# A change to a kernel

A Trainium2 kernel in raw Bass. Each change is traced through the code before it is run; then its result is given, and at the end why.

## The inputs

From the reference program:

~~~python
D_MODEL = 1024
BATCH = 1
SEQ = 256
DEPTH = 1
CHUNK = 64
HGRN_HEADS = 4
HGRN_DK = 128
HGRN_DV = 128
HGRN_WIDTH = HGRN_HEADS * HGRN_DK
HGRN_VWIDTH = HGRN_HEADS * HGRN_DV
HGRN_BLOCK = 16
HGRN_F_MIN = 1e-30
MLA_HEADS = 4
MLA_Q_RANK = 256
MLA_KV_RANK = 128
MLA_NOPE = 128
MLA_ROPE = 64
MLA_V = 128
MLA_QK = MLA_NOPE + MLA_ROPE
ROPE_THETA = 10000.0
Q_BLOCK = 128
MASK_VALUE = -1e30
S5_GROUPS = 32
S5_GROUP_CH = 16
S5_STATE = 64
S5_WIDTH = S5_GROUPS * S5_GROUP_CH
S5_DT_MIN = 0.001
S5_DT_MAX = 0.1
LRU_WIDTH = 512
LRU_BLOCKS = 8
LRU_BLOCK_W = LRU_WIDTH // LRU_BLOCKS
LRU_CONV = 4
LRU_C = 8.0
N_BRANCH = 4
BRANCH_WIDTH = 512
N_EXPERTS = 32
TOP_K = 4
EXPERT_FF = 1024
SWIGLU_ALPHA = 1.702
SWIGLU_LIMIT = 7.0
EXPERT_BLOCK = 256
DEEPNORM_ALPHA = (2.0 * DEPTH) ** 0.25
DEEPNORM_BETA = (8.0 * DEPTH) ** -0.25
LN_EPS = 1e-5
RMS_EPS = 1e-6
D_IN = sum(IN_SPLITS)
IN_OFFSETS = tuple(int(v) for v in np.cumsum(IN_SPLITS)[:-1])
~~~

The reference program's inputs, by name, type and shape:

~~~text
x: float32 [1, 256, 1024]
positions: int32 [1, 256]
w_in: float32 [1, 1024, 8128]
b_gate: float32 [1, 4, 1024]
hgrn_lb_logits: float32 [1, 512]
hgrn_norm_w: float32 [1, 512]
mla_q_norm_w: float32 [1, 256]
mla_wq_b: float32 [1, 256, 768]
mla_kv_norm_w: float32 [1, 128]
mla_wkv_b: float32 [1, 128, 1024]
s5_a_re: float32 [1, 32, 64]
s5_a_im: float32 [1, 32, 64]
s5_log_dt: float32 [1, 32]
s5_b_re: float32 [1, 32, 64, 16]
s5_b_im: float32 [1, 32, 64, 16]
s5_c_re: float32 [1, 32, 16, 64]
s5_c_im: float32 [1, 32, 16, 64]
s5_d: float32 [1, 32, 16]
s5_w_glu: float32 [1, 512, 512]
s5_b_glu: float32 [1, 512]
lru_conv_w: float32 [1, 4, 512]
lru_conv_b: float32 [1, 512]
lru_wa: float32 [1, 8, 64, 64]
lru_ba: float32 [1, 512]
lru_wx: float32 [1, 8, 64, 64]
lru_bx: float32 [1, 512]
lru_a_param: float32 [1, 512]
w_branch: float32 [1, 4, 512, 1024]
w_out: float32 [1, 1024, 1024]
ln1_w: float32 [1, 1024]
ln1_b: float32 [1, 1024]
ln2_w: float32 [1, 1024]
ln2_b: float32 [1, 1024]
router_w: float32 [1, 1024, 32]
router_b: float32 [1, 32]
moe_w1: float32 [1, 32, 1024, 2048]
moe_b1: float32 [1, 32, 2048]
moe_w2: float32 [1, 32, 1024, 1024]
moe_b2: float32 [1, 32, 1024]
~~~

## The kernel

This version passes the check below. Parts that the changes do not touch are left out, as marked.

~~~python
from contextlib import ExitStack
import numpy as np
import concourse.bass as bass
from concourse import mybir
ALU = mybir.AluOpType
ACT = mybir.ActivationFunctionType
F32 = mybir.dt.float32
I32 = mybir.dt.int32
U32 = mybir.dt.uint32
X = mybir.AxisListType.X
P = 128
SEQ = 256
D = 1024
KD = D // P
TH = SEQ // P
HEADS = 4
# ... lines 17 to 28 left out
NE = 32
TOPK = 4
FF = 1024
CAP = 64
NITEM = SEQ * TOPK // CAP
ALPHA = 2.0 ** 0.25
LN_EPS, RMS_EPS = 1e-5, 1e-6
F_MIN = 1e-30
LIMIT, SWA = 7.0, 1.702
# ... lines 38 to 65 left out
    s += [("wo", i) for i in range(4)]
    return s
COL = {"lx": LX, "lg": LG, "su": SU, "cq": CQ, "ckv": CKV, "gl": GL, "hf": HF, "hq": HQ, "hi": HI, "hg": HG}
STREAM = weight_stream()
PROJ = [c for c in STREAM if c[0] in COL]
NPAIR = NE // 2
AHEAD = NPAIR // 2
# ... lines 73 to 78 stand in the diff
            return ctx.enter_context(nc.sbuf_tensor(name, shape, dt))
        def sem(name):
            return ctx.enter_context(nc.semaphore(name))
        banks = ctx.enter_context(nc.psum_tensor("banks", [P, 8, 512], F32))
        bank = [banks[:, i, :] for i in range(8)]
        ring = sb("ring", [P, R2S * SLOT])
        merge_gate = ring[:, R1 * SLOT:].rearrange("p (c t) -> p c t", t=SEQ)
        ident = sb("ident", [P, P])
        ones = sb("ones", [P, P])
# ... lines 88 to 95 left out
        iota = sb("iota", [P, SEQ])
        vec = sb("vec", [P, NVEC])
        small = sb("small", [P, 512])
        acc = sb("acc", [P, KD, SEQ])
        yT = sb("yT", [P, NBR, HEADS, SEQ])
        xT = sb("xT", [P, KD, SEQ])
        ARENA = 16912
        arena = sb("arena", [P, ARENA])
        def at(off, *shape):
            n = int(np.prod(shape))
            assert off + n <= ARENA, (off, shape, ARENA)
            v = arena[:, off:off + n]
            if len(shape) == 1:
                return v
            names = "abcd"[:len(shape)]
            return v.rearrange(f"p ({' '.join(names)}) -> p {' '.join(names)}", **dict(zip(names[1:], shape[1:])))
        class At:
            def __init__(self, base):
                self.o = base
            def __call__(self, *shape):
                v = at(self.o, *shape)
# ... lines 117 to 130 left out
        xr = [at(1024, 2, SEQ), at(2048, 2, SEQ)]
        xi = [at(1536, 2, SEQ), at(2560, 2, SEQ)]
        zr, zi = at(3072, 2, SEQ), at(3584, 2, SEQ)
# ... lines 134 to 179 left out
        m = At(0)
        ALT = 5
        alt = [yT[:, 0:2].rearrange("p a b c -> p (a b c)"), yT[:, 2:4].rearrange("p a b c -> p (a b c)"),
               acc[:, :, :].rearrange("p a b -> p (a b)"), xT[:, :, :].rearrange("p a b -> p (a b)")]
        alt.append(at(4 * D, 2 * D))
        h_tok = m(2, D)
        y_acc = m(2, D)
# ... lines 187 to 199 stand in the diff
        wfull, rank = m(2, NE + 1), m(2, NE + 1)
# ... lines 201 to 207 stand in the diff
        rw = m(KD, NE)
        item_off = m(NITEM)
        item_ef = m(NITEM)
        cand = m(3, 96)
        top_i = sb("top_i", [P, 2, 8], U32)
        item_e = sb("item_e", [1, 32], I32)
        x_res = y_acc
        landed = [sem(f"landed{i}") for i in range(R2S)]
        alt_landed = [sem(f"alt_landed{i}") for i in range(ALT)]
        names = """chunk_used const_ready iota_ready iota_read x_in vec_in dt_in s5_in lru_in pos_in xT_psum xT_vec vec_psum vec_ready
            dt_rows dt_exp s5_small s5_mag s5_theta s5_trig0 exp_ready prep_psum prep_evac f_ready trig_ready bu_psum bu_free x_ready x_used
            y_evac gelu_ready glu_psum glu_gate yC_ready proj_evac xc_ready gate_psum gate_act absa_ready expa_ready sp_ready
# ... lines 220 to 228 stand in the diff
            return vec[:, VR[name] + i:VR[name] + i + n]
        slot_of = {c: i % R1 for i, c in enumerate(STREAM)}
        uses = [0] * R2S
        need = {}
        for i, c in enumerate(STREAM):
            uses[i % R1] += 1
            need[c] = 16 * uses[i % R1]
# ... lines 236 to 244 left out
        def chunk_source(c):
            if c[0] in COL:
                lo = COL[c[0]] + CW * c[1]
                w = 192 if c[0] == "ckv" else CW
                return (KD, w), w_in[:, :, lo:lo + w]
# ... lines 250 to 263 left out
        def expert_slot(c, odd=0):
            if odd and c < ALT:
                return alt[c]
            return slot(c, SLOT) if c < 8 else slot(c, 2, D)
        def landed_of(c, odd=0):
            return alt_landed[c] if odd and c < ALT else landed[c]
        def landed_count(c, n, odd):
            if c >= ALT:
                return (n + 1) * 16 + 16 * uses[c]
            if odd:
# ... lines 274 to 276 left out
        def _(sp):
# ... lines 278 to 293 left out
            for c in range(ALT):
                if c == 0:
                    sp.wait_ge(S["chunk_used"], len(STREAM))
                elif c == 3:
                    sp.wait_ge(S["logit_psum"], 1)
# ... lines 299 to 301 left out
            def load(e, odd, c, passes):
                sp.wait_ge(S["expert_chunk_used"], (passes - 1) * R2S + c + 1)
                sp.dma_start(expert_slot(c, odd), expert_source(e, c)).then_inc(landed_of(c, odd), 16)
            def first_chunks(n, odd):
                for c in range(ALT):
                    load(n + 2, odd, c, n + 1)
            def other_chunks(n, odd):
                for c in range(ALT, R2S):
                    load(n + 1, 1 - odd, c, n + 1)
            with sp.Fori(0, AHEAD) as p:
                for odd in range(2):
                    first_chunks(p * 2 + odd, odd)
                    other_chunks(p * 2 + odd, odd)
            with sp.Fori(AHEAD, NPAIR - 1) as p:
                for odd in range(2):
# ... lines 317 to 319 left out
            sp.wait_ge(S["expert_chunk_used"], (NE - 1) * R2S + ALT)
            sp.dma_start(ln_w, A["ln2_w"].to_broadcast([P, D])).then_inc(S["ln2_in"], 16)
            sp.dma_start(ln_b, A["ln2_b"].to_broadcast([P, D])).then_inc(S["ln2_in"], 16)
            sp.wait_ge(S["items_ready"], 1)
            n_items = sp.value_load(item_e[0:1, NITEM:NITEM + 1], min_val=0, max_val=NITEM)
            with sp.If(n_items > 0):
                with sp.Fori(0, n_items) as j:
                    e = sp.value_load(item_e[0:1, bass.ds(j, 1)], min_val=0, max_val=NE - 1)
                    for c in range(R2S):
                        sp.wait_ge(S["expert_chunk_used"], (j + NE - 1) * R2S + c + 1)
                        sp.dma_start(expert_slot(c), expert_source(e, c)).then_inc(landed[c], 16)
            for half in range(2):
                sp.wait_ge(S["out_ready"], half + 1)
                sp.dma_start(out[0][half * P:half * P + P, :], y_acc[:, half, :]).then_inc(S["out_sent"], 16)
            sp.wait_ge(S["out_sent"], 32)
        @block.gpsimd
        def _(pool):
            g = [0]
            def link(ins):
                g[0] += 1
                ins.then_inc(S["g_chain"], 1)
                pool.wait_ge(S["g_chain"], g[0])
            link(nc.gpsimd.memset(ident[:, :], 0.0))
            link(nc.gpsimd.affine_select(out=ident[:, :], in_=ident[:, :], compare_op=ALU.not_equal, fill=1.0,
                                         base=0, pattern=[[-1, P]], channel_multiplier=1))
            nc.gpsimd.memset(ones[:, :], 1.0).then_inc(S["const_ready"], 1)
# ... lines 346 to 348 left out
            nc.gpsimd.iota(iota_i[:, :], pattern=[[1, SEQ]], base=0, channel_multiplier=0).then_inc(S["iota_ready"], 1)
# ... lines 350 to 352 left out
            link(nc.gpsimd.affine_select(out=blockmask[:, :], in_=blockmask[:, :], compare_op=ALU.is_ge, fill=0.0,
                                         base=0, pattern=[[-16, 8]], channel_multiplier=1))
            link(nc.gpsimd.affine_select(out=blockmask[:, :], in_=blockmask[:, :], compare_op=ALU.is_ge, fill=0.0,
                                         base=15, pattern=[[16, 8]], channel_multiplier=-1))
            link(nc.gpsimd.memset(headmask[:, :], 1.0))
            link(nc.gpsimd.affine_select(out=headmask[:, :], in_=headmask[:, :], compare_op=ALU.is_ge, fill=0.0,
                                         base=0, pattern=[[-32, HEADS]], channel_multiplier=1))
            link(nc.gpsimd.affine_select(out=headmask[:, :], in_=headmask[:, :], compare_op=ALU.is_ge, fill=0.0,
                                         base=31, pattern=[[32, HEADS]], channel_multiplier=-1))
            link(nc.gpsimd.memset(earlier[:, :], 1.0))
            nc.gpsimd.affine_select(out=earlier[:, :], in_=earlier[:, :], compare_op=ALU.is_gt, fill=0.0,
                                    base=0, pattern=[[1, P]], channel_multiplier=-1).then_inc(S["const_ready"], 1)
            pool.wait_ge(S["x_used"], 8)
            pool.wait_ge(S["x_ready"], 8)
            for i in range(2):
                nc.gpsimd.memset(prod[i], 0.0).then_inc(S["prod_clear"], 1)
# ... lines 369 to 380 left out
        def _(act):
            ac = [0]
            def link(ins):
                ac[0] += 1
                ins.then_inc(S["a_chain"], 1)
                act.wait_ge(S["a_chain"], ac[0])
# ... lines 387 to 404 left out
            def evac_gate(n):
                b = projected(("gl", n))
                for j in range(2):
                    ins = nc.scalar.activation(merge_gate[:, 2 * n + j, :], b[:, j * SEQ:(j + 1) * SEQ], ACT.Sigmoid,
                                               bias=v_("bgate", 2 * n + j))
# ... lines 410 to 435 left out
            for i in range(2):
                b = projected(("su", i))
                nc.scalar.activation(su[:, 2 * i:2 * i + 2, :].rearrange("p a b -> p (a b)"), b[:, :], ACT.Copy).then_inc(S["proj_evac"], 1)
            for i in range(4):
                act.wait_ge(S["gate_psum"], i + 1)
                nc.scalar.activation(lr_r[:, i, :], bank[3 + i][:, 0:SEQ], ACT.Sigmoid, bias=v_("ba", i)).then_inc(S["gate_act"], 1)
                nc.scalar.activation(lr_i[:, i, :], bank[3 + i][:, SEQ:], ACT.Sigmoid, bias=v_("bx", i)).then_inc(S["gate_act"], 1)
# ... lines 443 to 446 left out
            nc.scalar.activation(cq_s.rearrange("p a b -> p (a b)"), b[:, :], ACT.Copy).then_inc(S["proj_evac"], 1)
            for i in range(4):
                act.wait_ge(S["prep_psum"], i + 1)
                dst = (bT[:, 0], bT[:, 1], cT[:, 0], cT[:, 1])[i]
                nc.scalar.activation(dst.rearrange("p a b -> p (a b)"), bank[3 + i][:, :], ACT.Copy, scale=-1.0 if i == 3 else 1.0)\
                    .then_inc(S["prep_evac"], 1)
            def trig(q):
# ... lines 454 to 456 left out
                nc.scalar.activation(c, c, ACT.Sin, scale=-TWO_PI_LOW, bias=half_pi[:, 0:1]).then_inc(S["trig_ready"], 1)
# ... lines 458 to 474 left out
            def root(v, nth):
                act.wait_ge(S["rs_req"], nth)
                nc.scalar.activation(v, v, ACT.Sqrt).then_inc(S["rs_ready"], 1)
# ... lines 478 to 485 left out
            nc.scalar.activation(ckv, b[:, 0:SEQ], ACT.Copy).then_inc(S["proj_evac"], 1)
            evac_decay(0)
            root(rst.rearrange("p a b -> p (a b)"), 1)
            for i in range(4):
# ... lines 490 to 493 left out
                nc.scalar.activation(yT[:, 2, i, :], bank[5 + i // 2][:, (i % 2) * SEQ:(i % 2 + 1) * SEQ], ACT.Sigmoid, bias=v_("bglu", i))\
# ... lines 495 to 498 left out
            for n in range(6):
# ... lines 500 to 503 left out
                dst = (qn[:, 0:2], qn[:, 2:4], kn[:, 0:2], kn[:, 2:4], vv[:, 0], vv[:, 1])[n]
                if n < 4:
                    dst = dst.rearrange("p a b -> p (a b)")
                nc.scalar.activation(dst, bank[(6, 7, 5, 6, 7, 5)[n]][:, :], ACT.Copy).then_inc(S["mla_evac"], 1)
# ... lines 508 to 512 left out
            for n in range(8 + 2):
                if n < 8:
# ... lines 515 to 518 left out
                    nc.scalar.activation(probs[n % 2][:, 0:nk], bank[3 + n % 2][:, 0:nk], ACT.Exp, bias=small[:, 192 + n:193 + n], scale=SM,
                                         accum_out=small[:, 200 + n:201 + n]).then_inc(S["sexp_ready"], 1)
                if n >= 1 and n - 1 < 8:
# ... lines 522 to 524 left out
                    nc.scalar.activation(probsT[i % 2][:, 0:nk, :].rearrange("p a b -> p (a b)"), bank[5 + i % 2][:, 0:nk * P], ACT.Copy).then_inc(S["pT_ready"], 1)
                if n >= 2 and n % 2 == 1:
                    h = (n - 3) // 2
                    act.wait_ge(S["o_psum"], h + 1)
                    nc.scalar.activation(yT[:, 1, h, :], bank[7][:, 0:SEQ], ACT.Copy).then_inc(S["o_evac"], 1)
                if n in (1, 3):
                    i = n // 2
                    b = projected(("hi", i))
                    for half in range(2):
                        ins = nc.scalar.activation(hg_v[:, half, 256 * i:256 * i + 256], b[:, half * 256:half * 256 + 256], ACT.Copy)
# ... lines 535 to 539 left out
            for i in range(2):
                act.wait_ge(S["hgT_psum"], i + 1)
                nc.scalar.activation(hg_kT[:, 4 * i:4 * i + 4, :].rearrange("p a b -> p (a b)"), bank[5 + i][:, :], ACT.Copy).then_inc(S["kT_ready"], 1)
            for h in range(HEADS):
# ... lines 544 to 546 left out
                nc.scalar.activation(hg_o[h % 2], b[:, 0:SEQ], ACT.Copy).then_inc(S["ho_evac"], 1)
                root(hg_rs[h % 2], 2 + h)
            assert proj_n[0] == len(PROJ)
# ... lines 550 to 553 left out
            act.dma_start(rb, A["router_b"].to_broadcast([P, NE])).then_inc(S["rb_in"], 16)
            act.dma_start(rw, A["router_w"].rearrange("(k p) n -> p k n", p=P)).then_inc(S["rw_in"], 16)
            act.wait_ge(S["b_clear"], 1)
            act.dma_start(b1_all[0:NE, :], A["moe_b1"]).then_inc(S["b_in"], 16)
            act.dma_start(b2_all[0:NE, :], A["moe_b2"]).then_inc(S["b_in"], 16)
            root(small[:, 314:315], 6)
            for r in range(4):
# ... lines 561 to 563 left out
                act.wait_ge(S["hT_psum"], r + 1)
                nc.scalar.activation(hT[:, 4 * kq:4 * kq + 4, half * P:half * P + P], bank[HT_BANK[half][kq]][:, :].rearrange("p (a b) -> p a b", a=4), ACT.Copy)\
                    .then_inc(S["hT_act"], 1)
            act.wait_ge(S["topexp_req"], 1)
            for half in range(2):
                nc.scalar.activation(small[:, 216 + 4 * half:220 + 4 * half], top[:, half, 0:TOPK], ACT.Exp, bias=small[:, 232 + half:233 + half],
                                     accum_out=small[:, 236 + half:237 + half]).then_inc(S["topexp_ready"], 1)
            act.wait_ge(S["wT_psum"], 1)
# ... lines 572 to 602 stand in the diff
        def _(pe):
            mm = nc.tensor.matmul
            st = [0]
            pj = [0]
            def chunk(c):
                i = st[0]
                assert STREAM[i] == c, (STREAM[i], c)
# ... lines 610 to 614 left out
            def proj(c, parts=(0, 1)):
# ... lines 616 to 623 left out
                for j in parts:
                    if c[0] == "hi":
                        for k in range(KD):
                            last = mm(b[:, j * CW:j * CW + CW], xT[:, k, j * P:j * P + P], w[:, k, :], start=k == 0, stop=k == KD - 1)
                    elif c[0] == "ckv" and j == 0:
                        for k in range(KD):
                            last = mm(b[:, 0:SEQ], w[:, k, 0:P], xT[:, k, :], start=k == 0, stop=k == KD - 1)
                    elif c[0] == "ckv":
                        pe.wait_ge(S["bu_free"], 8)
                        for half in range(2):
                            for k in range(KD):
                                for h in range(HEADS):
                                    last = mm(bank[3 + half][32 * h:32 * h + 32, SEQ:], w[:, k, P + R2 * half:P + R2 * half + R2], xT[:, k, :],
                                              start=k == 0, stop=k == KD - 1)
                    else:
                        for k in range(KD):
                            last = mm(b[:, j * SEQ:(j + 1) * SEQ], w[:, k, j * P:j * P + P], xT[:, k, :], start=k == 0, stop=k == KD - 1)
                if parts[-1] == 1:
                    last.then_inc(S["chunk_used"], 1)
            def merge(br, j, u):
# ... lines 644 to 648 left out
                for i in range(2):
                    for k in range(4):
                        c = 2 * (j % 2) + i
                        last = mm(bank[3 + u % 2][:, i * SEQ:(i + 1) * SEQ], w[:, k, c * P:(c + 1) * P], yT[:, br, k, :], start=k == 0, stop=k == 3)
# ... lines 653 to 655 left out
            for r in range(4):
                for kk in range(2):
                    for half in range(2):
                        k = 2 * r + kk
                        last = nc.tensor.transpose(bank[3 + r][:, kk * SEQ + half * P:kk * SEQ + half * P + P], x_tok[:, half, k * P:k * P + P], ident[:, :])
# ... lines 661 to 664 left out
            nc.tensor.transpose(bank[7][:, 0:NVEC], rows[0:NVEC, :], ident[0:NVEC, 0:NVEC])
            pe.wait_ge(S["dt_rows"], 1)
            nc.tensor.transpose(bank[7][:, P:P + S5T], small[0:S5T, 64:192], ident[0:S5T, 0:S5T]).then_inc(S["vec_psum"], 1)
# ... lines 668 to 671 left out
            for i in range(4):
                pe.wait_ge(S["xc_ready"], i + 1)
                mm(bank[3 + i][:, 0:SEQ], wa[:, i, :], xc[:, i, :], start=True, stop=True)
                mm(bank[3 + i][:, SEQ:], wx[:, i, :], xc[:, i, :], start=True, stop=True).then_inc(S["gate_psum"], 1)
# ... lines 676 to 680 left out
            for i in range(4):
                for q in range(4):
                    src = b_exp[:, i, 4 * q:4 * q + 4, :].rearrange("p a b -> p (a b)") if i < 2 else c_exp[:, i - 2, q, :]
                    last = nc.tensor.transpose(bank[3 + i][:, q * P:q * P + P], src, ident[:, :])
# ... lines 685 to 720 left out
            mm(bank[7][:, SEQ:], ones_128[:, :], sq[:, 2, :], start=True, stop=True).then_inc(S["ss_psum"], 1)
# ... lines 722 to 765 left out
            for n in range(8 + 2):
                if n < 8:
# ... lines 768 to 774 left out
                    mm(b[:, 0:nk], qm2[:, h, qt * P:qt * P + P], rp2[:, 1, 0:nk], start=False, stop=True).then_inc(S["s_psum"], 1)
                if 1 <= n <= 8:
# ... lines 777 to 780 left out
                    for kt in range(i % 2 + 1):
                        last = nc.tensor.transpose(bank[5 + i % 2][:, kt * P:kt * P + P], probs[i % 2][:, kt * P:kt * P + P], ident[:, :])
                    last.then_inc(S["pT_psum"], 1)
                if n >= 2:
# ... lines 785 to 789 left out
                    for kt in range(qt + 1):
                        last = mm(bank[7][:, qt * P:qt * P + P], vv[:, kt, h * VD:h * VD + VD], probsT[i % 2][:, kt, :], start=kt == 0, stop=kt == qt)
# ... lines 792 to 805 left out
            for n in range(8):
                last = nc.tensor.transpose(bank[5 + n // 4][:, (n % 4) * P:(n % 4 + 1) * P], grow[:, 8 * n:8 * n + 8, :].rearrange("p a b -> p (a b)"), ident[:, :])
# ... lines 808 to 815 left out
            def updates(h):
                for half in range(2):
                    n = 2 * h + half
                    pe.wait_ge(S["vx_ready"], n + 1)
                    for i in range(2):
# ... lines 821 to 823 left out
                        mm(bank[U_BANK[u % 4]][:, :], hg_kT[:, n, :], v_exp[n % 4][:, 4 * i:4 * i + 4, :].rearrange("p a b -> p (a b)"), start=True, stop=True)\
                            .then_inc(S["u_psum"], 1)
            def outputs(h):
# ... lines 827 to 830 left out
                for half in range(2):
                    lo = half * P
                    mm(b[:, lo:lo + P], hg_v[:, half, h * P:h * P + P], hg_bd[:, 2 * h + half, :], start=True, stop=False)
                    for t in range(8 * half, 8 * half + 8):
                        if t:
                            last = mm(b[:, t * BLK:t * BLK + BLK], state[h % 2][:, t - 1, :], q_inter[:, h * SEQ + t * BLK:h * SEQ + t * BLK + BLK],
                                      start=False, stop=t % 8 == 7)
                last.then_inc(S["ho_psum"], 1)
            def squares(h):
                pe.wait_ge(S["ho_evac"], 2 * h + 2)
                mm(bank[(7, 2)[h % 2]][:, SEQ:], ones_128[:, :], hg_sq[h % 2], start=True, stop=True).then_inc(S["hss_psum"], 1)
# ... lines 842 to 855 left out
            for half in range(2):
                for k in range(KD):
                    if half == 0 and k % 2 == 0:
                        pe.wait_ge(S["acc_ready"], k // 2 + 1)
                    for dh in range(2):
                        last = mm(bank[MIX_BANK[half][dh]][:, :], acc[:, k, half * P:half * P + P], wo[k // 2][:, k % 2, 512 * dh:512 * dh + 512],
                                  start=k == 0, stop=k == KD - 1)
                    if half and k % 2:
# ... lines 864 to 879 stand in the diff
                    if k % 4 == 3:
                        last.then_inc(S["hT_psum"], 1)
                for k in range(KD):
                    if k % 4 == 0:
# ... lines 884 to 894 stand in the diff
            mm(bank[4][:, NE:2 * NE], earlier[:, :], member[:, 1, :], start=True, stop=False)
            mm(bank[4][:, NE:2 * NE], ones[:, :], member[:, 0, :], start=False, stop=True)
            mm(bank[4][:, 2 * NE:3 * NE], ones[:, :], member[:, 0, :], start=True, stop=False)
            mm(bank[4][:, 2 * NE:3 * NE], ones[:, :], member[:, 1, :], start=False, stop=True).then_inc(S["rank_psum"], 1)
            pe.wait_ge(S["route_ready"], 1)
# ... lines 900 to 907 stand in the diff
                        pe.wait_ge(landed[c], item * 16 + (NPAIR + 1) * 16 + 16 * uses[c])
                    else:
                        pe.wait_ge(landed_of(c, odd), landed_count(c, n, odd))
# ... lines 911 to 926 stand in the diff
                    w = expert_slot(c)
                    for kk in range(2):
                        r = 2 * (c - 8) + kk
                        fh, j = r // 4, r % 4
# ... lines 931 to 937 stand in the diff
            def combine(m_, n, rows_):
# ... lines 939 to 969 stand in the diff
            V = nc.vector
            vc = [0]
            base = [0]
            tail = [False]
            fc = [0]
            def link(ins):
                if tail[0]:
                    fc[0] += 1
                    ins.then_inc(S["f_chain"], 1)
                    dve.wait_ge(S["f_chain"], fc[0])
                    return
                vc[0] += 1
                ins.then_inc(S["v_chain"], 1)
                dve.wait_ge(S["v_chain"], base[0] + vc[0])
            def inverse_root(dst, src, eps, nth):
                link(V.tensor_scalar(dst, src, eps, None, ALU.add))
                V.reciprocal(dst, dst).then_inc(S["rs_req"], 1)
                dve.wait_ge(S["rs_ready"], nth)
# ... lines 988 to 990 left out
            V.tensor_copy(iota[:, :], iota_i[:, :]).then_inc(S["iota_read"], 1)
# ... lines 992 to 1221 left out
            def merge(br, j):
# ... lines 1223 to 1229 left out
                dst = acc[:, 2 * j:2 * j + 2, :].rearrange(flat)
                V.tensor_tensor(dst if u < 4 else m_tmp, bank[3 + u % 2][:, :], gate, ALU.mult).then_inc(S["merge_used"], 1)
# ... lines 1232 to 1256 left out
            dve.wait_ge(S["prod_clear"], 2)
# ... lines 1258 to 1311 left out
            V.memset(wTd, 0.0)
            V.memset(b2_all, 0.0)
            V.memset(b1_all, 0.0).then_inc(S["b_clear"], 1)
            link(V.memset(rank, -1.0))
            V.tensor_scalar(esel, ones[:, 0:CAP], ident[:, 0:1], None, ALU.mult).then_inc(S["esel_ready"], 1)
            def norm(half, dst, src, nth):
                st_ = small[:, 300:312].rearrange("p (a b) -> p a b", a=2)
                for dh in range(2):
                    link(V.bn_stats(st_[:, dh, :], src[:, half, 512 * dh:512 * dh + 512]))
# ... lines 1321 to 1324 left out
                return V.tensor_tensor(dst[:, half, :], src[:, half, :], ln_b, ALU.add)
            dve.wait_ge(S["xres_in"], 16)
            dve.wait_ge(S["ln_in"], 32)
            for half in range(2):
                if half:
                    dve.wait_ge(S["chunk_used"], len(STREAM))
                else:
                    dve.wait_ge(S["mix_psum"], 1)
                for dh in range(2):
                    link(V.scalar_tensor_tensor(x_res[:, half, 512 * dh:512 * dh + 512], x_res[:, half, 512 * dh:512 * dh + 512], ALPHA,
                                                bank[MIX_BANK[half][dh]][:, :], ALU.mult, ALU.add))
                norm(half, h_tok, x_res, 6 + half).then_inc(S["h_ready"], 1)
            dve.wait_ge(S["h_ready"], 2)
            dve.wait_ge(S["logit_psum"], 1)
            dve.wait_ge(S["rb_in"], 16)
# ... lines 1340 to 1346 left out
            ins.then_inc(S["topexp_req"], 1)
            link(V.tensor_copy(sm(320, 8).rearrange("p (a b) -> p a b", a=2), top_i[:, :, 0:TOPK]))
            link(V.tensor_tensor(oneh, iota[:, 0:NE].unsqueeze(1).to_broadcast([P, 2 * TOPK, NE]),
                                 sm(320, 8).unsqueeze(2).to_broadcast([P, 2 * TOPK, NE]), ALU.is_equal))
# ... lines 1351 to 1353 left out
            V.tensor_copy(small[:, 505:506], member[:, 1, 31:32]).then_inc(S["member_ready"], 1)
            dve.wait_ge(S["topexp_ready"], 2)
            link(V.reciprocal(small[:, 238:240], small[:, 236:238]))
            link(V.tensor_tensor(sm(216, 8).rearrange("p (a b) -> p a b", a=2), sm(216, 8).rearrange("p (a b) -> p a b", a=2),
                                 small[:, 238:240].unsqueeze(2).to_broadcast([P, 2, TOPK]), ALU.mult))
            link(V.tensor_tensor(oneh, oneh, sm(216, 8).unsqueeze(2).to_broadcast([P, 2 * TOPK, NE]), ALU.mult))
            for half in range(2):
                link(V.tensor_reduce(wfull[:, half, 0:NE], chosen[half], X, ALU.add))
            V.memset(wfull[:, :, NE:NE + 1], 0.0).then_inc(S["route_ready"], 1)
            dve.wait_ge(S["rank_psum"], 1)
# ... lines 1364 to 1384 stand in the diff
                                     float(CAP * (b + 1)), None, ALU.is_gt))
            link(V.tensor_tensor_scan(cand[:, 1, :], ones[:, 0:96], cand[:, 0, :], 0.0, ALU.mult, ALU.add))
            link(V.tensor_copy(small[:, 507:508], cand[:, 1, 95:96]))
            link(V.tensor_tensor(cand[:, 1, :], cand[:, 1, :], cand[:, 0, :], ALU.mult))
            for dst, expert_code in ((item_ef, True), (item_off, False)):
                for b in range(3):
                    link(V.tensor_scalar(code[:, :, b:b + 1], iota[:, 0:NE].unsqueeze(2), 1.0 if expert_code else 0.0,
                                         0.0 if expert_code else float(CAP * (b + 1)), ALU.mult, ALU.add))
                link(V.tensor_scalar(small[:, 340:356], iota[:, 0:NITEM], 1.0, None, ALU.add))
                link(V.tensor_tensor(cmp, cand[:, 1, :].unsqueeze(1).to_broadcast([P, NITEM, 96]),
                                     small[:, 340:356].unsqueeze(2).to_broadcast([P, NITEM, 96]), ALU.is_equal))
                link(V.tensor_tensor(cmp, cmp, cand[:, 2, :].unsqueeze(1).to_broadcast([P, NITEM, 96]), ALU.mult))
# ... lines 1397 to 1446 stand in the diff
            for half in range(2):
                st_ = small[:, 300:312].rearrange("p (a b) -> p a b", a=2)
                src = y_acc
                for dh in range(2):
                    link(V.bn_stats(st_[:, dh, :], src[:, half, 512 * dh:512 * dh + 512]))
                link(V.bn_aggr(small[:, 312:314], st_))
                inverse_root(small[:, 314:315], small[:, 313:314], LN_EPS, 8 + half)
                link(V.tensor_scalar(src[:, half, :], src[:, half, :], small[:, 312:313], small[:, 314:315], ALU.subtract, ALU.mult))
                link(V.tensor_tensor(src[:, half, :], src[:, half, :], ln_w, ALU.mult))
                ins = V.tensor_tensor(src[:, half, :], src[:, half, :], ln_b, ALU.add)
                ins.then_inc(S["out_ready"], 1)
# ... lines 1458 to 1467 left out
def kernel(**inputs):
# ... lines 1469 to 1474 left out
    for name, shape in SHAPES.items():
        a = _np.ascontiguousarray(inputs[name])
        if shape is not None:
# ... lines 1478 to 1487 left out
~~~

## The check

Each version is built for the chip and then run in the instruction-level simulator with its race detector on. The run must end, and the outputs must be finite and agree with the reference within bounds. A version can fail by a data race, a semaphore race, a deadlock, NaN or inf, wrong values, a read of memory that it has not written, or a refusal by the build. The simulator fills memory that was never written with NaN and refuses most reads of bytes that still belong to an earlier tile.

## Change 1, to the kernel above

~~~diff
--- before.py
+++ after.py
@@ -73,6 +73,7 @@
 MIX_BANK = ((0, 1), (5, 6))
 HT_BANK = ((2, 3), (5, 7))
 U_BANK = (0, 1, 5, 6)
+COMB_BANK = (6, 7, 2, 3)
 def encoder_layer(nc, A, out, dbg=None):
     with ExitStack() as ctx:
         def sb(name, shape, dt=F32):
@@ -187,13 +188,14 @@
         assert m.o == 4 * D
         ln_w, ln_b = m(D), m(D)
         b1_all = m(2 * FF)
-        xg = m(KD, CAP)
+        xg = m(KD, 2 * CAP)
+        cmp_at = m.o
         g1, g2, g3 = m(512), m(512), m(512)
         actT = m(4, P)
         y_pair = m(D)
         wselT = m(2, P)
         hT = xT
-        sel = m(2, CAP)
+        sel = m(2, 2 * CAP)
         wsel = m(2, P)
         esel = m(CAP)
         logits = m(2, NE)
@@ -201,7 +203,7 @@
         member = m(2, NE)
         top = m(2, 8)
         b2_all = m(D)
-        cmp = m(NITEM, 96)
+        cmp = at(cmp_at, NITEM, 96)
         oneh = cmp.rearrange("p a b -> p (a b)")[:, 0:2 * TOPK * NE].rearrange("p (a b) -> p a b", b=NE)
         wTd = m(2, P)
         rb = m(NE)
@@ -220,9 +222,8 @@
             lru_exp lru_b2 lru_sqrt yD_ready cos_req cos_ready sq_ready ss_psum norm_ready mla_psum mla_evac mla_masked
             s_psum smax_ready sexp_ready p_norm pT_psum pT_ready o_psum o_evac lbe_req lbe_ready g_ready p_ready p_used hgT_psum kT_ready bd_ready
             vx_ready u_psum u_used st_ready ho_psum ho_evac hss_psum yA_ready merge_psum merge_used acc_ready xres_in ln_in h_ready
-            hT_psum hT_act rw_in logit_psum rs_req rs_ready rb_in b_in b_clear topexp_req topexp_ready route_ready rank_psum wT_psum wT_ready b2_psum b2_used
-            esel_ready sel_ready member_ready mix_psum prod_clear xg_psum xg_ready expert_chunk_used gmin_ready sig_ready act_ready at_psum at_ready ypair_vec ypair_act
-            wselT_psum wselT_ready comb_psum comb_used ln2_in out_ready out_sent v_chain f_chain a_chain g_chain items_ready
+            hT_psum hT_act rw_in logit_psum rs_req rs_ready rb_in b_in b_clear topexp_req topexp_ready route_ready rank_psum wT_psum wT_ready esel_ready sel_ready member_ready mix_psum prod_clear xg_psum xg_ready expert_chunk_used gmin_ready sig_ready act_ready at_psum at_ready ypair_vec ypair_act
+            wsel_ready wselT_psum wselT_ready comb_psum comb_used ln2_in out_ready out_sent v_chain f_chain a_chain g_chain items_ready
             """.split()
         S = {n: sem(n) for n in names}
         def v_(name, i=0, n=1):
@@ -572,31 +573,33 @@
             nc.scalar.activation(wTd[0:NE].rearrange("p a b -> p (a b)"), bank[6][0:NE, 0:2 * P], ACT.Copy).then_inc(S["wT_ready"], 1)
             def gathered(g):
                 act.wait_ge(S["xg_psum"], g + 1)
-                nc.scalar.activation(xg.rearrange("p a b -> p (a b)"), bank[5][:, :], ACT.Copy).then_inc(S["xg_ready"], 1)
-            def expert(n, u, gather_next=None):
+                nc.scalar.activation(xg.rearrange("p (a k) t -> p a (k t)", a=2), banks[:, 2:4, :], ACT.Copy).then_inc(S["xg_ready"], 1)
+            def weights(m_):
+                act.wait_ge(S["wselT_psum"], m_ + 1)
+                nc.scalar.activation(wselT.rearrange("p a b -> p (a b)"), bank[7][:, 0:256], ACT.Copy).then_inc(S["wselT_ready"], 1)
+            def expert(n, u, weights_of=None, gather_next=None):
                 act.wait_ge(S["gmin_ready"], n + 1)
                 nc.scalar.activation(g3, g1, ACT.Sigmoid, scale=SWA).then_inc(S["sig_ready"], 1)
+                if weights_of is not None:
+                    weights(weights_of)
                 act.wait_ge(S["at_psum"], n + 1)
-                nc.scalar.activation(actT.rearrange("p a b -> p (a b)"), bank[6][:, :], ACT.Copy).then_inc(S["at_ready"], 1)
+                nc.scalar.activation(actT.rearrange("p a b -> p (a b)"), bank[5][:, :], ACT.Copy).then_inc(S["at_ready"], 1)
                 if gather_next is not None:
                     gathered(gather_next)
                 act.wait_ge(S["expert_chunk_used"], n * R2S + R2S)
                 nc.scalar.activation(y_pair[64 * u:64 * u + 64, 0:512], bank[4][0:64, :], ACT.Copy).then_inc(S["ypair_act"], 1)
-            def weights(m_):
-                act.wait_ge(S["wselT_psum"], m_ + 1)
-                nc.scalar.activation(wselT.rearrange("p a b -> p (a b)"), bank[7][:, 0:256], ACT.Copy).then_inc(S["wselT_ready"], 1)
             gathered(0)
-            with act.Fori(0, NPAIR) as p:
-                expert(p * 2, 0, p * 2 + 1)
-                weights(p)
-                expert(p * 2 + 1, 1, p * 2 + 2)
+            expert(0, 0)
+            with act.Fori(0, NPAIR - 1) as p:
+                expert(p * 2 + 1, 1, p, p + 1)
+                expert(p * 2 + 2, 0)
+            expert(NE - 1, 1, NPAIR - 1)
             act.wait_ge(S["items_ready"], 1)
             n_items = act.value_load(item_e[0:1, NITEM:NITEM + 1], min_val=0, max_val=NITEM)
             with act.If(n_items > 0):
                 with act.Fori(0, n_items) as j:
-                    gathered(j + NE + 1)
-                    weights(j + NPAIR)
-                    expert(j + NE, 0)
+                    gathered(j + NPAIR)
+                    expert(j + NE, 0, j + NPAIR)
             for half in range(2):
                 root(small[:, 314:315], 8 + half)
         @block.tensor
@@ -864,16 +867,16 @@
                         last.then_inc(S["chunk_used"], 1)
                 if half == 0:
                     last.then_inc(S["mix_psum"], 1)
-            def bias(g, u):
-                pe.wait_ge(S["esel_ready"], g + 1)
+            def bias(n):
+                pe.wait_ge(S["esel_ready"], n + 1)
                 for i in range(2):
                     for ct in range(2):
-                        mm(bank[2 * u + i][64 * ct:64 * ct + 64, :], esel, b1_all[:, i * FF + ct * 512:i * FF + ct * 512 + 512], start=True, stop=False)
+                        mm(bank[i][64 * ct:64 * ct + 64, :], esel, b1_all[:, i * FF + ct * 512:i * FF + ct * 512 + 512], start=True, stop=False)
             pe.wait_ge(S["rw_in"], 16)
             for half in range(2):
                 if half:
                     pe.wait_ge(S["b_in"], 32)
-                    bias(0, 0)
+                    bias(0)
                 pe.wait_ge(S["h_ready"], half + 1)
                 for k in range(KD):
                     last = nc.tensor.transpose(bank[HT_BANK[half][k // 4]][:, (k % 4) * P:(k % 4 + 1) * P], h_tok[:, half, k * P:k * P + P], ident[:, :])
@@ -884,11 +887,12 @@
                         pe.wait_ge(S["hT_act"], 2 * half + 1 + k // 4)
                     last = mm(bank[4][:, half * NE:half * NE + NE], hT[:, k, half * P:half * P + P], rw[:, k, :], start=k == 0, stop=k == KD - 1)
             last.then_inc(S["logit_psum"], 1)
-            def gather(g):
+            def gather(g, cols=2 * CAP):
                 pe.wait_ge(S["sel_ready"], g + 1)
                 for k in range(KD):
                     for half in range(2):
-                        last = mm(bank[5][:, k * CAP:k * CAP + CAP], h_tok[:, half, k * P:k * P + P], sel[:, half, :], start=half == 0, stop=half == 1)
+                        last = mm(bank[2 + k // 4][:, (k % 4) * P:(k % 4) * P + cols], h_tok[:, half, k * P:k * P + P], sel[:, half, 0:cols],
+                                  start=half == 0, stop=half == 1)
                 last.then_inc(S["xg_psum"], 1)
             pe.wait_ge(S["member_ready"], 1)
             mm(bank[4][:, 0:NE], earlier[:, :], member[:, 0, :], start=True, stop=True)
@@ -900,8 +904,9 @@
             for half in range(2):
                 last = nc.tensor.transpose(bank[6][0:NE, half * P:half * P + P], wfull[:, half, 0:NE], ident[:, :])
             last.then_inc(S["wT_psum"], 1)
-            def expert(n, u, g, gather_next=None, item=None):
+            def first_layer(n, u, g, item=None):
                 odd = 0 if item is not None else u
+                col = 0 if item is not None else u * CAP
                 pe.wait_ge(S["xg_ready"], g + 1)
                 for c in range(8):
                     if item is not None and c < ALT:
@@ -911,16 +916,16 @@
                     w = expert_slot(c, odd)
                     for i in range(2):
                         for ct in range(2):
-                            last = mm(bank[2 * u + i][64 * ct:64 * ct + 64, :], xg[:, c, :], w[:, i * FF + ct * 512:i * FF + ct * 512 + 512], start=False, stop=c == 7)
+                            last = mm(bank[i][64 * ct:64 * ct + 64, :], xg[:, c, col:col + CAP], w[:, i * FF + ct * 512:i * FF + ct * 512 + 512],
+                                      start=False, stop=c == 7)
                     last.then_inc(S["expert_chunk_used"], 1)
-                if gather_next is not None:
-                    pe.wait_ge(S["b2_used"], 1)
-                    bias(gather_next, 1 - u)
-                    gather(gather_next)
+            def second_layer(n, odd, bias_next=None):
                 pe.wait_ge(S["act_ready"], n + 1)
                 for j in range(4):
-                    last = nc.tensor.transpose(bank[6][:, j * P:j * P + P], g1[:, j * P:j * P + P], ident[:, :])
+                    last = nc.tensor.transpose(bank[5][:, j * P:j * P + P], g1[:, j * P:j * P + P], ident[:, :])
                 last.then_inc(S["at_psum"], 1)
+                if bias_next is not None:
+                    bias(bias_next)
                 pe.wait_ge(S["at_ready"], n + 1)
                 for c in range(8, 12):
                     pe.wait_ge(landed[c], landed_count(c, n, odd))
@@ -931,7 +936,10 @@
                         for dh in range(2):
                             last = mm(bank[4][64 * dh:64 * dh + 64, :], actT[:, j, 64 * fh:64 * fh + 64], w[:, kk, 512 * dh:512 * dh + 512], start=r == 0, stop=r == 7)
                     last.then_inc(S["expert_chunk_used"], 1)
-            def weights(rows_):
+            def weights(m_, rows_=P):
+                if rows_ == P:
+                    pe.wait_ge(S["comb_used"], m_ * 4 + 4)
+                    pe.wait_ge(S["wsel_ready"], m_ + 1)
                 for half in range(2):
                     last = nc.tensor.transpose(bank[7][0:rows_, half * P:half * P + P], wsel[:, half, 0:rows_], ident[:, :])
                 last.then_inc(S["wselT_psum"], 1)
@@ -939,31 +947,41 @@
                 pe.wait_ge(S["wselT_ready"], m_ + 1)
                 pe.wait_ge(S["ypair_act"], n)
                 pe.wait_ge(S["ypair_vec"], n)
+                pe.wait_ge(S["comb_used"], m_ * 4 + 4)
                 for i in range(4):
                     half, dh = i // 2, i % 2
-                    if i >= 2:
-                        pe.wait_ge(S["comb_used"], m_ * 4 + i - 1)
-                    mm(bank[6 + i % 2][:, :], wselT[0:rows_, half, :], y_pair[0:rows_, 512 * dh:512 * dh + 512], start=True, stop=True).then_inc(S["comb_psum"], 1)
-                pe.wait_ge(S["comb_used"], m_ * 4 + 4)
+                    mm(bank[COMB_BANK[i]][:, :], wselT[0:rows_, half, :], y_pair[0:rows_, 512 * dh:512 * dh + 512], start=True, stop=True).then_inc(S["comb_psum"], 1)
+            def second_bias():
+                pe.wait_ge(S["wT_ready"], 1)
+                for i in range(4):
+                    half, dh = i // 2, i % 2
+                    mm(bank[COMB_BANK[i]][:, :], wTd[:, half, :], b2_all[:, 512 * dh:512 * dh + 512], start=True, stop=True).then_inc(S["comb_psum"], 1)
             gather(0)
-            pe.wait_ge(S["wT_ready"], 1)
-            for half in range(2):
-                for dh in range(2):
-                    last = mm(bank[(2, 3, 6, 7)[2 * half + dh]][:, :], wTd[:, half, :], b2_all[:, 512 * dh:512 * dh + 512], start=True, stop=True)
-            last.then_inc(S["b2_psum"], 1)
-            with pe.Fori(0, NPAIR) as p:
-                expert(p * 2, 0, p * 2, p * 2 + 1)
-                weights(P)
-                expert(p * 2 + 1, 1, p * 2 + 1, p * 2 + 2)
+            first_layer(0, 0, 0)
+            second_bias()
+            second_layer(0, 0, 1)
+            with pe.Fori(0, NPAIR - 1) as p:
+                first_layer(p * 2 + 1, 1, p)
+                weights(p)
+                gather(p + 1)
+                second_layer(p * 2 + 1, 1, p * 2 + 2)
+                first_layer(p * 2 + 2, 0, p + 1)
                 combine(p, p * 2 + 2, P)
+                second_layer(p * 2 + 2, 0, p * 2 + 3)
+            first_layer(NE - 1, 1, NPAIR - 1)
+            weights(NPAIR - 1)
+            second_layer(NE - 1, 1)
+            combine(NPAIR - 1, NE, P)
             pe.wait_ge(S["items_ready"], 1)
             n_items = pe.value_load(item_e[0:1, NITEM:NITEM + 1], min_val=0, max_val=NITEM)
             with pe.If(n_items > 0):
                 with pe.Fori(0, n_items) as j:
-                    bias(j + NE + 1, 1)
-                    gather(j + NE + 1)
-                    weights(CAP)
-                    expert(j + NE, 1, j + NE + 1, item=j)
+                    bias(j + NE)
+                    pe.wait_ge(S["comb_used"], j * 4 + (NPAIR + 1) * 4)
+                    gather(j + NPAIR, CAP)
+                    weights(j + NPAIR, CAP)
+                    first_layer(j + NE, 0, j + NPAIR, item=j)
+                    second_layer(j + NE, 1)
                     combine(j + NPAIR, j + NE + 1, CAP)
         @block.vector
         def _(dve):
@@ -1364,21 +1382,27 @@
             rk_ = rank[:, :, 0:NE]
             link(V.scalar_tensor_tensor(rk_, bank[4][:, 0:2 * NE].rearrange("p (a b) -> p a b", a=2), 1.0, member, ALU.add, ALU.mult))
             link(V.tensor_scalar(rk_, rk_, -1.0, None, ALU.add))
-            def select(g, u, e, off=None, unit=True):
-                if unit:
-                    V.tensor_scalar(esel, ones[:, 0:CAP], ident[:, bass.ds(e, 1)], None, ALU.mult).then_inc(S["esel_ready"], 1)
+            def bias_row(e):
+                V.tensor_scalar(esel, ones[:, 0:CAP], ident[:, bass.ds(e, 1)], None, ALU.mult).then_inc(S["esel_ready"], 1)
+            def select(p):
                 for half in range(2):
-                    rk = rank[:, half, bass.ds(e, 1)]
-                    w = wfull[:, half, bass.ds(e, 1)]
-                    if off is None:
-                        V.tensor_scalar(sel[:, half, :], iota[:, 0:CAP], rk, None, ALU.is_equal)
-                        ins = V.tensor_scalar(wsel[:, half, u * CAP:(u + 1) * CAP], iota[:, 0:CAP], rk, w, ALU.is_equal, ALU.mult)
-                    else:
-                        link(V.tensor_scalar(sel[:, half, :], iota[:, 0:CAP], off, rk, ALU.add, ALU.is_equal))
-                        ins = V.tensor_scalar(wsel[:, half, 0:CAP], sel[:, half, :], w, None, ALU.mult)
+                    for u in range(2):
+                        ins = V.tensor_scalar(sel[:, half, u * CAP:(u + 1) * CAP], iota[:, 0:CAP], rank[:, half, bass.ds(p * 2 + u, 1)], None, ALU.is_equal)
+                ins.then_inc(S["sel_ready"], 1)
+            def weigh(p):
+                for half in range(2):
+                    for u in range(2):
+                        ins = V.tensor_scalar(wsel[:, half, u * CAP:(u + 1) * CAP], iota[:, 0:CAP], rank[:, half, bass.ds(p * 2 + u, 1)],
+                                              wfull[:, half, bass.ds(p * 2 + u, 1)], ALU.is_equal, ALU.mult)
+                ins.then_inc(S["wsel_ready"], 1)
+            def select_item(e, off):
+                bias_row(e)
+                for half in range(2):
+                    link(V.tensor_scalar(sel[:, half, 0:CAP], iota[:, 0:CAP], off, rank[:, half, bass.ds(e, 1)], ALU.add, ALU.is_equal))
+                    ins = V.tensor_scalar(wsel[:, half, 0:CAP], sel[:, half, 0:CAP], wfull[:, half, bass.ds(e, 1)], None, ALU.mult)
                 ins.then_inc(S["sel_ready"], 1)
             dve.wait_ge(S["route_ready"], 1)
-            select(0, 0, 0, unit=False)
+            select(0)
             code = cand[:, 2, :].rearrange("p (a b) -> p a b", b=3)
             for b in range(3):
                 link(V.tensor_scalar(cand[:, 0, :].rearrange("p (a b) -> p a b", b=3)[:, :, b:b + 1], bank[4][:, 2 * NE:3 * NE].unsqueeze(2),
@@ -1397,50 +1421,63 @@
                 link(V.tensor_reduce(dst, cmp, X, ALU.add))
             link(V.tensor_copy(item_e[0:1, 0:NITEM], item_ef[0:1, :]))
             V.tensor_copy(item_e[0:1, NITEM:NITEM + 1], small[0:1, 507:508]).then_inc(S["items_ready"], 1)
-            dve.wait_ge(S["b2_psum"], 1)
-            for half in range(2):
-                for dh in range(2):
-                    link(V.scalar_tensor_tensor(y_acc[:, half, 512 * dh:512 * dh + 512], h_tok[:, half, 512 * dh:512 * dh + 512], ALPHA,
-                                                bank[(2, 3, 6, 7)[2 * half + dh]][:, :], ALU.mult, ALU.add))
-            V.tensor_copy(small[:, 508:509], y_acc[:, 1, 0:1]).then_inc(S["b2_used"], 1)
             dve.wait_ge(S["items_ready"], 1)
-            before = vc[0]
-            def swiglu(n, u, hb):
+            def swiglu(n, u, esel_next=None):
                 dve.wait_ge(S["expert_chunk_used"], n * R2S + 8)
-                V.tensor_scalar(g1, bank[2 * hb][:, :], LIMIT, None, ALU.min).then_inc(S["gmin_ready"], 1)
-                link(V.tensor_scalar(g2, bank[2 * hb + 1][:, :], LIMIT, -LIMIT, ALU.min, ALU.max))
+                V.tensor_scalar(g1, bank[0][:, :], LIMIT, None, ALU.min).then_inc(S["gmin_ready"], 1)
+                link(V.tensor_scalar(g2, bank[1][:, :], LIMIT, -LIMIT, ALU.min, ALU.max))
                 dve.wait_ge(S["sig_ready"], n + 1)
                 link(V.scalar_tensor_tensor(g2, g2, 1.0, g1, ALU.add, ALU.mult))
                 V.tensor_tensor(g1, g2, g3, ALU.mult).then_inc(S["act_ready"], 1)
+                if esel_next is not None:
+                    bias_row(esel_next)
+            def second_out(n, u):
                 dve.wait_ge(S["expert_chunk_used"], n * R2S + R2S)
                 V.tensor_copy(y_pair[64 * u:64 * u + 64, 512:1024], bank[4][64:128, :]).then_inc(S["ypair_vec"], 1)
-            def combine(m_):
+            def combine(m_, first=False):
                 for i in range(4):
                     half, dh = i // 2, i % 2
                     dst = y_acc[:, half, 512 * dh:512 * dh + 512]
                     dve.wait_ge(S["comb_psum"], m_ * 4 + i + 1)
-                    V.tensor_tensor(dst, dst, bank[6 + i % 2][:, :], ALU.add).then_inc(S["comb_used"], 1)
-            with dve.Fori(0, NPAIR) as p:
+                    if first:
+                        ins = V.scalar_tensor_tensor(dst, h_tok[:, half, 512 * dh:512 * dh + 512], ALPHA, bank[COMB_BANK[i]][:, :], ALU.mult, ALU.add)
+                    else:
+                        ins = V.tensor_tensor(dst, dst, bank[COMB_BANK[i]][:, :], ALU.add)
+                    ins.then_inc(S["comb_used"], 1)
+            swiglu(0, 0, 1)
+            combine(0, first=True)
+            weigh(0)
+            second_out(0, 0)
+            before = vc[0]
+            with dve.Fori(0, NPAIR - 1) as p:
                 base[0] = p * 4
-                dve.wait_ge(S["xg_psum"], p * 2 + 1)
-                select(p * 2 + 1, 1, p * 2 + 1)
-                swiglu(p * 2, 0, 0)
-                dve.wait_ge(S["xg_psum"], p * 2 + 2)
+                dve.wait_ge(S["xg_psum"], p + 1)
+                select(p + 1)
+                swiglu(p * 2 + 1, 1, p * 2 + 2)
+                second_out(p * 2 + 1, 1)
+                swiglu(p * 2 + 2, 0, p * 2 + 3)
+                dve.wait_ge(S["comb_used"], p * 4 + 4)
+                combine(p + 1)
                 dve.wait_ge(S["wselT_psum"], p + 1)
-                select(p * 2 + 2, 0, p * 2 + 2)
-                swiglu(p * 2 + 1, 1, 1)
-                combine(p)
-            per_pair = vc[0] - before
-            assert per_pair == 4, per_pair
+                weigh(p + 1)
+                second_out(p * 2 + 2, 0)
+            assert vc[0] - before == 4, vc[0] - before
+            base[0] = (NPAIR - 2) * 4
+            swiglu(NE - 1, 1)
+            second_out(NE - 1, 1)
+            dve.wait_ge(S["comb_used"], NPAIR * 4)
+            combine(NPAIR)
             n_items = dve.value_load(item_e[0:1, NITEM:NITEM + 1], min_val=0, max_val=NITEM)
             before = vc[0]
             with dve.If(n_items > 0):
                 with dve.Fori(0, n_items) as j:
-                    base[0] = j * 4 + (NPAIR - 1) * 4
+                    base[0] = j * 4 + (NPAIR - 2) * 4
                     e = dve.value_load(item_e[0:1, bass.ds(j, 1)], min_val=0, max_val=NE - 1)
-                    select(j + NE + 1, 0, e, item_off[:, bass.ds(j, 1)])
-                    swiglu(j + NE, 0, 1)
-                    combine(j + NPAIR)
+                    select_item(e, item_off[:, bass.ds(j, 1)])
+                    swiglu(j + NE, 0)
+                    second_out(j + NE, 0)
+                    dve.wait_ge(S["comb_used"], j * 4 + (NPAIR + 1) * 4)
+                    combine(j + NPAIR + 1)
             assert vc[0] - before == 4, vc[0] - before
             dve.wait_ge(S["ln2_in"], 32)
             tail[0] = True
~~~

### Trace

1. Hunks in order.
- COMB_BANK = (6,7,2,3) is added.
- xg grows to m(8,128) and sel to m(2,128). cmp becomes `at(cmp_at, NITEM, 96)`, over g1, g2, g3.
- Semaphores b2_psum and b2_used go; wsel_ready comes.
- ACT: gathered reads banks 2 and 3, actT comes from bank 5, and the loop is peeled by one expert.
- PE: bias uses only banks 0 and 1, gather fills banks 2 and 3 for a pair, expert splits into first_layer and second_layer, and combine uses four banks without inner waits.
- DVE: select, weigh, bias_row and select_item; the b2 sum becomes `combine(0, first=True)`; loops, base and item counts change.

2. Space and aliases. NITEM = 256*4/64 = 16, so cmp is 1536 elements, exactly g1+g2+g3. xg adds 512, sel adds 128 and the separate cmp's 1536 go, so the arena use shrinks. Does cmp collide with g1..g3? The last cmp reader is `link(V.tensor_reduce(dst, cmp, X, ALU.add))`. DVE then writes g1 in swiglu(0), and ACT writes g3 only after gmin_ready. Closed. The tiles after xg shift. Who last read the bytes that rb and rw now cover lies in left-out lines.

3. Operands. gathered writes `xg.rearrange("p (a k) t -> p a (k t)", a=2)`, [128,2,512], from `banks[:, 2:4, :]`, [128,2,512]. The Trainium skill's advanced details page says one instruction may read several PSUM banks. Each gather matmul writes at most 128 columns of one bank. Starts on successive k clear the bits of columns already finished, not their data, so the sums survive. Legal.

4. Banks 0, 1 and esel. bias(n+1) overwrites banks 0 and 1 after esel_ready n+2. DVE emits that from bias_row after both clamps and after the wait on v_chain, so the reads precede it. esel counts: 1 initially, 2 in swiglu(0), 2p+3 and 2p+4 in trip p, 32 after p=14. bias(31) waits 32; item bias(32+j) waits 33+j, which select_item supplies. esel is rewritten only after expert_chunk_used n*12+8, later than bias(n) on PE. Closed.

5. Banks 2, 3, 6, 7. gather(0) follows the hT_act waits of the logits. second_bias follows first_layer(0), hence `xg_ready` 1, and waits wT_ready for bank 6. weights(p) waits comb_used 4p+4 before bank 7, and gather(p+1) comes after it on PE. p=0: 4, from combine(0). p=7: 32, from combine(7). p=14: 60. PE combine(p) follows first_layer(2p+2), which waited xg_ready p+2, so banks 2 and 3 were evacuated; wselT_ready p+1 frees bank 7. Item j waits comb_used 68+4j before its gather; combine(16) makes 68. Closed.

6. Banks 4 and 5. Removing b2_used drops PE's wait for DVE's count reads of bank 4. second_layer(0) waits act_ready 1, given by DVE after those reads, so the wait is replaced. second_layer(n+1) into bank 4 needs act_ready n+2, after second_out(n) on DVE, and at_ready n+2, after ACT's y_pair copy. ACT reads partitions 0-63 and DVE 64-127 of bank 4, different quadrants. Bank 5 is rewritten after at_ready of the previous expert. Closed.

7. SBUF tiles. xg for pair p+1 is copied after gather(p+1), which follows first_layer(2p+1) on PE, the last reader of the old xg. sel is rewritten after xg_psum p+1. wsel is rewritten after wselT_psum p+1. y_pair rows 0-63 for expert 2p+2 are written after its chunk 12, behind PE combine(p). combine(p) waits ypair counts 2p+2, experts 0..2p+1. Closed.

8. Deadlock. PE first_layer(0), second_bias; DVE swiglu(0), with ACT's sigmoid; PE second_layer(0) with esel_ready 2. DVE combine(0) makes comb_used 4, and weigh(0) makes wsel_ready 1. Trip 0: PE weights(0) passes; gather(1) needs sel_ready 2, which DVE gives after second_out(0). ACT runs sigmoid(1), weights(0), actT, gathered(1), y_pair. The last pair asks wsel_ready 16 and wselT_psum 16, both reached. The chunk count stays 12 per expert. No cycle.

9. v_chain. Two swiglus make 4 links per trip: base 4p fits. After 15 trips the true count is before+60. base 56 with vc = before+5 waits before+61, right. Items start at before+63 with base 56+4j, right. select_item's 2 plus swiglu's 2 make 4. Item second_layer passes odd=1, but chunks 8..11 take the `c >= ALT` branch, so the landing count is unaffected.

10. y_acc on DVE: are successive read-after-writes ordered? The VectorE page warns that DVE queue order does not make a same-engine read-after-write safe. In the loop `dve.wait_ge(S["comb_used"], p * 4 + 4)` precedes combine(p+1), and `NPAIR * 4` precedes combine(16). Item j waits 68+4j. Those close.

11. After the final combine, what orders the layer norm? The first read is `link(V.bn_stats(st_[:, dh, :], src[:, half, 512 * dh:512 * dh + 512]))` with half=0, dh=0, reading y_acc[:,0,0:512]. Combine's i=0 wrote it. Between them stand three other adds with waits on comb_psum, the item branch, and `dve.wait_ge(S["ln2_in"], 32)`. ln2_in comes from SP DMAs gated by `(NE - 1) * R2S + ALT`, earlier than the last combine. No comb_used 68 (or later) wait stands on DVE there.

12. Could comb_psum carry the order indirectly? Before the change PE waited `comb_used, m_ * 4 + i - 1` before i=2 and i=3, so DVE's comb_psum waits for i=2 and i=3 implied that the adds to half 0 had completed. The change deletes those waits: PE now waits only comb_used m*4+4 ahead of all four matmuls, covering the previous combine. So comb_psum says nothing about this combine's adds, and the removed wait has no substitute. The second bn_stats comes after f_chain 1, a later DVE completion; only the first read is left bare. With no items it is combine(16) that is exposed; with items, the last item's combine.

13. Strength. The page reports that on silicon one intervening DVE op removed the stale value, so the value may be right with three adds between. The detector judges ordering, and the code elsewhere puts a link or self-wait on its printed dependent DVE pairs, such as `dve.wait_ge(S["h_ready"], 2)`. Whether the detector credits three intervening instructions is not stated.

14. Forecast. Banks, counts and slots close. The one open access is the first bn_stats of y_acc[:,0,0:512] after the last combine, unordered on every schedule. A data race report is the likeliest end; a pass remains possible if same-engine distance is credited.

Verdict before the run: it fails with a data race (chance of passing: 38 in 100).

### Result

The version failed with a data race.

~~~text
RaceCondition: Single-core race (core 0)
READ(arena) without proper synchronization with prior op WRITE(arena) which is DVE instruction #1015, but this READ is only synchronized with DVE instructions through #1014.
Prior Instruction I-4618 : DVE TensorTensor wait:S[comb_psum]>=65 out=[dt.float32@arena_set+2048:[[16912, 128], [1, 512]]] in=[dt.float32@arena_set+2048:[[16912, 128], [1, 512]], dt.float32@banks_set+3072:[[4096, 128], [1, 512]]] op=AluOpType.add  update:S[comb_used]++1
Current Instruction I-4751 : DVE BNStats wait:S[ln2_in]>=32 out=[dt.float32@small_set+300:[[512, 128], [1, 6]]] in=[dt.float32@arena_set+2048:[[16912, 128], [1, 512]]]  update:S[f_chain]++1
~~~

## Trying a fix

Steps 11 and 12 found it. `combine(NPAIR)` at i=0 waits comb_psum 65 and writes `y_acc[:, 0, 0:512]` as #1015; the BNStats wait, ln2_in 32, leaves DVE synchronized only through #1014. A comb_used wait must end `combine(NPAIR)` and each item trip.

~~~diff
--- before.py
+++ after.py
@@ -1468,4 +1468,5 @@
             dve.wait_ge(S["comb_used"], NPAIR * 4)
             combine(NPAIR)
+            dve.wait_ge(S["comb_used"], (NPAIR + 1) * 4)
             n_items = dve.value_load(item_e[0:1, NITEM:NITEM + 1], min_val=0, max_val=NITEM)
             before = vc[0]
@@ -1479,4 +1480,5 @@
                     dve.wait_ge(S["comb_used"], j * 4 + (NPAIR + 1) * 4)
                     combine(j + NPAIR + 1)
+                    dve.wait_ge(S["comb_used"], j * 4 + (NPAIR + 2) * 4)
             assert vc[0] - before == 4, vc[0] - before
             dve.wait_ge(S["ln2_in"], 32)
~~~

Combines 0 to 16 give comb_used 68, exactly the new first wait; item j adds four and reaches 72+4j, the second. All the adds then precede `bn_stats`, with or without items. Each wait asks only for DVE increments already issued, so neither can block, and no chain count moves. The remaining risk is a fault hidden behind this one in the tail or in left-out lines; the main loop already ran past the detector. Chance of passing: 91 in 100.

The patched version passed the check.

The run confirms that the first wait closes the reported race; the patched version was not run on a chip. The patch cures the fault: each wait counts completed adds. The failing run reached the tail with no item's add, so the wait in the item trip is not proven by itself.

## Why change 1 failed

The rule comes from the message: a DVE read must be synchronized with the prior DVE write, and queue order does not count.

Before the change, PE's `pe.wait_ge(S["comb_used"], m_ * 4 + i - 1)` stood ahead of its third and fourth matmuls, so DVE's own waits on `comb_psum` for them implied that both half-0 adds were complete.

On a chip the harm is doubtful: the Trainium skill's VectorE page measured that one intervening DVE op removes stale reads, and three adds intervene here. Likely only the checker objects; not run.

The trace in hindsight. The forecast was right, and steps 11 and 12 decided it. The counts recompute: 68+4j before an item's combine, 56 as the v_chain base after the loop, esel at 32 after the last trip. Step 13's open doubt is settled: the checker gives no credit for three intervening instructions. Step 2 left the earlier readers of the bytes under rb and rw to unprinted lines; the patched version passes without touching them.

To carry over. When a change removes a wait on another engine, list the same-engine read-after-writes that it ordered indirectly, and follow the last iteration into the code after the loop, on both the taken and the skipped branch.
